# A change to a kernel

A Trainium2 kernel in Tile for eight cores. Each change is traced through the code before it is run; then its result is given, and at the end why.

## The inputs

From the reference program:

~~~python
D_MODEL = 1024
BATCH = 1
SEQ = 512
DEPTH = 2
CTX_LEN = 256
GRID_W = 64
HEAD_DIM = 64
FOURIER_W = 256
FOURIER_GROUPS = 4
ATTN_HEADS = 6
ATTN_KV_HEADS = 2
ATTN_GROUP = ATTN_HEADS // ATTN_KV_HEADS
ATTN_W = ATTN_HEADS * HEAD_DIM
KV_W = ATTN_KV_HEADS * HEAD_DIM
RWKV_HEADS = 6
RWKV_W = RWKV_HEADS * HEAD_DIM
MIX_W = FOURIER_W + ATTN_W + RWKV_W
WINDOW = 128
BLOCK = 128
ROPE_BASE = 10000.0
DECAY_LORA = 64
ICLR_LORA = 64
GATE_LORA = 128
CONV_W = 3
FFN_DIM = 2752
N_MOD = 9
NORM_EPS = 1e-6
GN_EPS = 64e-5
IN_WIDTHS = (FOURIER_W, ATTN_W, KV_W, KV_W, RWKV_W, RWKV_W, RWKV_W, DECAY_LORA, DECAY_LORA, ICLR_LORA, ICLR_LORA, GATE_LORA)
IN_W = FOURIER_W + ATTN_W + 2 * KV_W + 3 * RWKV_W + 2 * DECAY_LORA + 2 * ICLR_LORA + GATE_LORA
kernel_name = 'hybrid_fourier_swa_rwkv7_prefix_dit'
_drawn_inputs = setup_float32
def setup_float32(seed: int = 0) -> dict:
    key = jax.random.key(0)
    ks = jax.random.split(key, 32)
    L, D, F = DEPTH, D_MODEL, FFN_DIM
    f32 = jnp.float32
    def nrm(i, shape, scale):
        return jax.random.normal(ks[i], shape, f32) * scale
    return {
        'x': nrm(0, (BATCH, SEQ, D), 1.0),
        'c': nrm(1, (BATCH, D), 1.0),
        'ctx': nrm(2, (BATCH, CTX_LEN, D), 1.0),
        'c_ctx': nrm(3, (D,), 1.0),
        'mod_w': nrm(4, (L, D, N_MOD * D), 0.5 * D ** -0.5),
        'mod_b': nrm(5, (L, N_MOD * D), 0.02),
        'norm_g': 1.0 + nrm(6, (L, 6, D), 0.05),
        'ffn1_wi': nrm(7, (L, D, 2 * F), D ** -0.5),
        'ffn1_wo': nrm(8, (L, F, D), F ** -0.5),
        'mix_w_in': nrm(9, (L, D, IN_W), D ** -0.5),
        'mix_w_out': nrm(10, (L, MIX_W, D), MIX_W ** -0.5),
        'attn_sink': nrm(11, (L, ATTN_HEADS), 0.5),
        'rwkv_conv': nrm(12, (L, CONV_W, 3 * RWKV_W), 0.2).at[:, CONV_W // 2].add(1.0),
        'rwkv_w0': jax.random.uniform(ks[13], (L, 2, RWKV_W), f32, -6.0, 1.0),
        'rwkv_w2': nrm(14, (L, 2, DECAY_LORA, RWKV_W), 0.1),
        'rwkv_a0': nrm(15, (L, 2, RWKV_W), 0.5),
        'rwkv_a2': nrm(16, (L, 2, ICLR_LORA, RWKV_W), 0.5 * ICLR_LORA ** -0.5),
        'rwkv_g2': nrm(17, (L, GATE_LORA, RWKV_W), GATE_LORA ** -0.5),
        'rwkv_k_k': 0.85 + nrm(18, (L, RWKV_W), 0.05),
        'rwkv_k_a': 1.0 + nrm(19, (L, RWKV_W), 0.05),
        'rwkv_r_k': nrm(20, (L, RWKV_HEADS, HEAD_DIM), 0.1),
        'rwkv_ln_g': 1.0 + nrm(21, (L, RWKV_W), 0.05),
        'rwkv_ln_b': nrm(22, (L, RWKV_W), 0.02),
        'ffn2_wi': nrm(23, (L, D, 2 * F), D ** -0.5),
        'ffn2_wo': nrm(24, (L, F, D), F ** -0.5),
    }
def setup_float32(seed=0):
    import zlib
    import numpy as np
    out = dict(_drawn_inputs(seed))
    spreads = {}
    factors = {'attn_sink': 64.0,
     'rwkv_w2': 4.426,
     'rwkv_k_k': 15.117,
     'rwkv_k_a': 3.852,
     'rwkv_ln_g': 13.609,
     'rwkv_ln_b': 33.991}
    for name, (base, spread) in spreads.items():
        noise = np.random.default_rng([zlib.crc32(name.encode()), seed]).standard_normal(out[name].shape)
        drawn = base * np.exp(spread * noise) if base else spread * noise
        out[name] = jnp.asarray(drawn.astype(out[name].dtype))
    for name, factor in factors.items():
        out[name] = (out[name] * factor).astype(out[name].dtype)
    return out
def setup_inputs():
    return {k: jnp.asarray(v).astype(jnp.bfloat16) for k, v in setup_float32(0).items()}
~~~

## The kernel

This version passes the check below. Parts that the changes do not touch are left out, as marked.

~~~python
import numpy as np
import ml_dtypes
import concourse.bass as bass
from concourse import mybir
from concourse.kernels.custom_comms import mesh
F32 = mybir.dt.float32
BF = mybir.dt.bfloat16
ALU = mybir.AluOpType
ACT = mybir.ActivationFunctionType
AX = mybir.AxisListType
G8 = [list(range(8))]
AXES = ("core_a", "core_b", "hbm")
# ... lines 13 to 31 left out
def _consts():
# ... lines 33 to 36 left out
    same = blk[:, None] == blk[None, :]
    lt = s[:, None] < s[None, :]
    le = s[:, None] <= s[None, :]
    st = [same & lt, same & lt.T]
# ... lines 41 to 62 left out
    pm = np.zeros((128, 128), np.float32)
# ... lines 64 to 66 left out
    rope = np.zeros((8, 128, 2, 2, 96), np.float32)
    for r in range(8):
        ang = np.zeros((128, 96))
        for dd in range(128):
            f = dd % 32
            if f < 16:
                ang[dd, :64] = r * inv[f]
            else:
                ang[dd, :64] = np.arange(64) * inv[f - 16]
        sg = np.where(d % 64 < 32, -1.0, 1.0)[:, None]
        co, si = np.cos(ang), np.sin(ang) * sg
# ... lines 78 to 90 stand in the diff
        ql = np.arange(64) + 64 * r
        qc = np.arange(32) + 32 * r
        for R in range(8):
            kl = np.arange(64) + 64 * R
            kc = np.arange(32) + 32 * R
            th = 2 * np.pi * ((kl[:, None] * ql[None]) % 512) / 512
            df[r, :64, R, 0:64] = np.cos(th) / np.sqrt(512)
            df[r, :64, R, 96:160] = np.sin(th) / np.sqrt(512)
            th = 2 * np.pi * ((kc[:, None] * qc[None]) % 256) / 256
            df[r, 64:, R, 64:96] = np.cos(th) / np.sqrt(256)
            df[r, 64:, R, 160:192] = np.sin(th) / np.sqrt(256)
    c["dft"] = _bf(df.astype(np.float32))
    f = np.arange(64)
    th = 2 * np.pi * ((f[:, None] * f[None]) % 64) / 64
    cd = np.zeros((128, 2, 128))
# ... lines 106 to 108 left out
    c["cd"] = _bf(cd.astype(np.float32))
# ... lines 110 to 120 left out
    K = _Kern(tc, ins, outs)
    K.run()
class _Kern:
    def __init__(self, tc, ins, outs):
        self.tc, self.nc, self.ins, self.outs = tc, tc.nc, ins, outs
        self.flip = 0
    def ps(self, shape, dt=F32, tag="ps"):
        return self.psum.tile(shape, dt, name=tag, tag=tag, bufs={"ps": 5, "at": 2, "atp": 1}[tag])
    def after(self, dma, inst):
        if inst is not None:
            self.tc.add_manual_dep(dma.ins, inst.ins.name, mybir.DependencyInfo(mybir.DependencyClass.Sync, mybir.DependencyReason.DATA), reason="pace")
        return dma
    def load(self, out, in_):
        d = self.nc.sync.dma_start(out=out, in_=in_)
        self.after(d, self.gate)
        return d
    def feed(self, inst, n=1):
        self.gate = inst
# ... lines 139 to 145 left out
    def copy(self, out, in_):
        self.flip ^= 1
        if self.flip:
            self.nc.scalar.copy(out, in_)
        else:
            self.nc.vector.tensor_copy(out, in_)
    def acopy(self, out, in_):
        self.nc.scalar.copy(out, in_)
    def vcopy(self, out, in_):
        self.nc.vector.tensor_copy(out, in_)
    def tt(self, out, a, b, op, eng=None):
        (eng or self.nc.vector).tensor_tensor(out=out, in0=a, in1=b, op=op)
    def stt(self, out, a, s, b, op0, op1):
        self.nc.vector.scalar_tensor_tensor(out=out, in0=a, scalar=s, in1=b, op0=op0, op1=op1)
    def mm(self, out, lhsT, rhs, start=True, stop=True):
        return self.nc.tensor.matmul(out, lhsT, rhs, start=start, stop=stop)
# ... lines 162 to 164 left out
        nc.scalar.activation(tmp, x, ACT.Exp, scale=-1.0)
        nc.scalar.activation(tmp, tmp, ACT.Ln, bias=self.b_one[0:n])
        nc.scalar.activation(out, tmp, ACT.Exp, scale=-1.0)
    def run(self):
        tc, nc, ins = self.tc, self.nc, self.ins
        self.gate = None
# ... lines 171 to 173 left out
        with tc.sbuf_pool(name="cst", bufs=1) as cst, tc.sbuf_pool(name="wts", bufs=2) as wts, \
# ... lines 175 to 178 left out
            with tc.sbuf_pool(name="ffnA", bufs=1, reuse_waits="tile") as p:
                self.rounds([self.ffn_in(0, 0, c, p) for c in range(3)])
                rest = self.ffn(0, 0, p, [], lambda c: self.chain(self.ffn_post(0, 0, c), self.mix_in(0, c)))
                self.drain(rest)
            self.mixer(0)
            with tc.sbuf_pool(name="ffnB", bufs=1, reuse_waits="tile") as p:
# ... lines 185 to 187 left out
                self.drain(rest)
            self.mixer(1)
            with tc.sbuf_pool(name="ffnC", bufs=1, reuse_waits="tile") as p:
                self.rounds([self.chain(self.mix_post(1, c), self.ffn_in(1, 1, c, p)) for c in range(2)])
                rest = self.ffn(1, 1, p, [], lambda c: self.chain(self.ffn_post(1, 1, c), self.final(c, p)))
                self.drain(rest)
# ... lines 194 to 198 left out
    def step(g):
        if g is not None:
            next(g, None)
    @staticmethod
    def drain(gens):
        for g in gens:
            for _ in g:
                pass
# ... lines 207 to 218 left out
    def setup(self):
        tc, nc, ins, cst = self.tc, self.nc, self.ins, self.cst
# ... lines 221 to 224 left out
        C = {}
        mpc = tc.sbuf_pool(name="modp", bufs=1)
        mp = mpc.__enter__()
# ... lines 228 to 249 left out
        self.C = C
        ld("ident")
        self.ident = C["ident"]
# ... lines 253 to 258 left out
        self.b_eps, self.b_gn, self.b_one = bia[:, 0:1], bia[:, 1:2], bia[:, 2:3]
# ... lines 260 to 266 left out
        self.RhT = cst.tile([128, 12, 96], BF, name="RhT")
        nc.gpsimd.memset(self.RhT[:], 0.0)
        self.xs = [cst.tile([128, 8, 32], F32, name="x%d" % c) for c in range(3)]
        pt = self.ps([128, 8, 96], BF)
        for k in range(8):
            nc.tensor.transpose(pt[:, k, :], xt[:, k * 128:(k + 1) * 128], self.ident[0:96, 0:96])
        for c in range(3):
            self.copy(self.xs[c][:], pt[:, :, 32 * c:32 * c + 32])
        pr = self.ps([128, 2, 128], BF)
        for i in range(2):
            nc.tensor.transpose(pr[:, i, :], rows[:, i, :], self.ident[:])
        rT = cst.tile([128, 2, 128], F32, name="rT")
        nc.vector.tensor_copy(rT[:], pr[:])
        self.gT = rT[:, 0, 0:96].rearrange("p (l g k) -> p l g k", l=2, g=6)
        self.mbT = rT[:, 1, 16:34].rearrange("p (l t) -> p l t", l=2)
        self.convT = rT[:, 1, 34:88].rearrange("p (l m) -> p l m", l=2)
        cT = rT[:, 1, 0:16]
        th = cst.tile([128, 16], F32, name="cth")
        self.sigmoid(th[:], cT, th[:])
        scT = self.scT = cst.tile([128, 8, 2], BF, name="scT")
        self.tt(scT[:].rearrange("p k c -> p c k"), th[:].rearrange("p (c k) -> p c k", c=2), cT.rearrange("p (c k) -> p c k", c=2), ALU.mult)
        self.modA = cst.tile([128, L, 3, 8, 2], F32, name="modA")
        self.modB = cst.tile([128, L, 3, 8, 2], F32, name="modB")
# ... lines 290 to 297 stand in the diff
        nc.gpsimd.memset(self.lw2[:], 0.0)
        self.la2 = cst.tile([128, 2, 384], BF, name="la2")
        nc.gpsimd.memset(self.la2[:], 0.0)
# ... lines 301 to 307 stand in the diff
        mpc.__exit__(None, None, None)
        self.ld, self.arrs = ld, arrs
    def mods(self, l, mw, stream):
# ... lines 311 to 318 stand in the diff
        self.msend = nc.vector.tensor_tensor(out=msend[:].rearrange("p (t c) -> p t c", c=2), in0=pm[:],
                                             in1=self.mbT[:, l, :].unsqueeze(2).to_broadcast([128, 9, 2]), op=ALU.add)
        mall = mp.tile([128, 8, 18], F32, name="mall")
        self.gather(mall[:], msend[:], stream)
        mv = mall[:].rearrange("p r f -> p (r f)").rearrange("p (i k c) -> p i k c", i=9, k=8)
        for j in range(3):
            gp = self.gT[:, l, 2 * j, :].unsqueeze(2).to_broadcast([128, 8, 2])
            gq = self.gT[:, l, 2 * j + 1, :].unsqueeze(2).to_broadcast([128, 8, 2])
            self.stt(self.modA[:, l, j], mv[:, 3 * j + 1], 1.0, gp, ALU.add, ALU.mult)
            nc.vector.tensor_copy(self.modB[:, l, j], mv[:, 3 * j])
            self.stt(self.modC[:, l, j], mv[:, 3 * j + 2], 0.5 if j != 1 else 1.0, gq, ALU.mult, ALU.mult)
    def rstd_of(self, c, pieces):
        nc, pool = self.nc, self.nrm
        sq = pool.tile([128, 8, 32], BF, name="nsq%d" % c, tag="nsq%d" % c)
        for k0, h in pieces:
            nc.scalar.activation(sq[:, k0:k0 + h.shape[1], :], h, ACT.Square)
        yield
# ... lines 336 to 352 left out
    def postnorm(self, l, j, c, pieces):
        x = self.xs[c]
        oc = self.nrm.tile([128, 8, 32], F32, name="noc%d" % c, tag="nxa%d" % c)
# ... lines 356 to 367 left out
    def load_ffn(self, l, which):
        nc, ins, pid = self.nc, self.ins, self.pid
        nm = "ffn1" if which == 0 else "ffn2"
# ... lines 371 to 389 left out
    def ffn(self, l, which, p, pend, make_tail):
        tc, nc, ins = self.tc, self.nc, self.ins
# ... lines 392 to 411 left out
        def W(c, d2s):
            for d2 in d2s:
                if d2 == 0:
                    send[c] = p.tile([128, 8, 8, 32], BF, name="send%d" % c)
                po = self.ps([128, 2, 8, 32], tag="at")
# ... lines 417 to 426 left out
        st = self.step
# ... lines 428 to 435 left out
        with tc.manual_schedule(engines={mybir.EngineType.PE}):
            if pend:
# ... lines 438 to 440 left out
                self.drain(pend)
# ... lines 442 to 445 left out
            if n == 3:
# ... lines 447 to 450 left out
                self.drain(t[0:1])
            else:
                st(t[0]); W(1, (0, 1)); st(t[0]); W(1, (2, 3)); st(t[0])
                self.drain(t[0:1])
        return t[1:]
    def ffn_post(self, l, which, c):
        po = self.ps([128, 8, 32])
# ... lines 458 to 461 left out
    def load_mix(self, l):
        src = self.ins["mix_w_in"][l].rearrange("(k p) f -> p k f", p=128)
        def w(k):
            if k == 0:
                self.w_in = self.wmix.tile([128, 8, IN_W], BF, name="w_in", offset=0)
            self.load(self.w_in[:, k], src[:, k])
        return [lambda k=k: w(k) for k in range(8)] + [lambda: self.load_mix_small(l)]
    def load_mix_small(self, l):
        nc, ins = self.nc, self.ins
        for z in range(2):
            self.load(self.lw2[64 * z:64 * z + 64, z, :], ins["rwkv_w2"][l, z])
            self.load(self.la2[64 * z:64 * z + 64, z, :], ins["rwkv_a2"][l, z])
        self.load(self.lb[0:1, 0, :], ins["rwkv_w0"][l:l + 1].rearrange("o z c -> o (z c)"))
        self.load(self.lb[0:1, 1, :], ins["rwkv_a0"][l:l + 1].rearrange("o z c -> o (z c)"))
        g2 = self.wmix.tile([128, 384], BF, name="g2", offset=55296)
        self.load(g2[:], ins["rwkv_g2"][l])
        pr = self.wmix.tile([96, 5, 384], BF, name="prow", offset=56064)
        for i, k in enumerate(("rwkv_k_k", "rwkv_k_a", "rwkv_r_k", "rwkv_ln_g", "rwkv_ln_b")):
            a = ins[k][l:l + 1]
# ... lines 481 to 490 stand in the diff
                                           in1=self.convT[:, l, :].unsqueeze(2).to_broadcast([128, 27, 128]), op=ALU.mult), self.gate)
        self.diag = diag
    def load_wout(self, l):
        wo = self.wmix.tile([128, 8, D], BF, name="w_out", offset=38912)
        src = self.ins["mix_w_out"][l].rearrange("(k p) f -> p k f", p=128)
        for kk in range(2):
            self.load(wo[:, 4 * kk:4 * kk + 4], src[:, 4 * kk:4 * kk + 4])
        self.w_out = wo
    def mixer(self, l):
        tc, nc, C = self.tc, self.nc, self.C
        ident = self.ident
        w = self.w_in
        with tc.sbuf_pool(name="mix%d" % l, bufs=1) as p:
            h = self.hm
            def proj(ps_ap, cols):
                for k in range(8):
                    self.mm(ps_ap, cols(k), h[:, k, 0:96], k == 0, k == 7)
# ... lines 508 to 510 left out
            ball = p.tile([128, 8, 32], BF, name="ball")
# ... lines 512 to 548 left out
            self.mm(pp[:].rearrange("p t q -> p (t q)"), C["perm"][:], qs[:].rearrange("p t q -> p (t q)"))
            qr = p.tile([128, 4, 96], F32, name="qr")
            t2 = p.tile([128, 4, 96], F32, name="qr2")
            rope = C["rope"]
            nc.gpsimd.tensor_tensor(out=qr[:, 0:3], in0=qs[:, 0:3], in1=rope[:, 0, 0:1, :].to_broadcast([128, 3, 96]), op=ALU.mult)
            nc.gpsimd.tensor_tensor(out=qr[:, 3:4], in0=qs[:, 3:4], in1=rope[:, 0, 1:2, :], op=ALU.mult)
            self.tt(t2[:, 0:3], pp[:, 0:3], rope[:, 1, 0:1, :].to_broadcast([128, 3, 96]), ALU.mult)
            self.tt(t2[:, 3:4], pp[:, 3:4], rope[:, 1, 1:2, :], ALU.mult)
            kT = p.tile([128, 96], BF, name="kTs")
            self.tt(kT[:], qr[:, 3], t2[:, 3], ALU.add)
            kall = p.tile([128, 8, 96], BF, name="kall")
            fvall = p.tile([96, 8, 384], BF, name="fvall")
            with tc.collective(replica_groups=G8, shared_outs=[kall[:], fvall[:]], sems=2, stream="kv") as cc:
                s2, s3 = cc.sems
                i2 = cc.remote_dma_broadcast_einops(kall[:], kT[:], remote_sem=s2, repeat="R p f -> S p R f")
                i3 = cc.remote_dma_broadcast_einops(fvall[:], fvs[:], remote_sem=s3, repeat="R p f -> S p R f")
# ... lines 565 to 592 stand in the diff
        pz = self.ps([128, 2, 192], tag="at")
        for ft in range(2):
            for R in range(8):
                self.mm(pz[:, ft, :], fvall[:, R, ft * 128:(ft + 1) * 128], C["dft"][:, R, :], R == 0, R == 7)
        cz = p.tile([128, 2, 192], BF, name="cz")
        nc.scalar.copy(cz[:], pz[:])
        py = self.ps([128, 2, 96], tag="at")
        for ft in range(2):
# ... lines 601 to 660 stand in the diff
        pl = self.ps([128, 3, 96])
        for i, o in enumerate((O_LW, O_LA, O_G)):
            proj(pl[:, i, :], lambda k, o=o: w[:, k, o:o + 128])
        lw_in = p.tile([128, 96], BF, name="lw_in")
        nc.scalar.activation(lw_in[:], pl[:, 0, :], ACT.Tanh)
        la_in = p.tile([128, 96], BF, name="la_in")
        nc.scalar.copy(la_in[:], pl[:, 1, :])
        tg = p.tile([128, 96], F32, name="lg_t")
        nc.scalar.activation(tg[:], pl[:, 2, :], ACT.Tanh, scale=0.5)
        lg_in = p.tile([128, 96], BF, name="lg_in")
        nc.vector.tensor_scalar(out=lg_in[:], in0=tg[:], scalar1=0.5, scalar2=0.5, op0=ALU.mult, op1=ALU.add)
        self.lo = (lw_in, la_in, lg_in)
    def lora_mid(self, p):
        nc = self.nc
        lw_in, la_in, lg_in = self.lo
# ... lines 676 to 688 left out
        cst = -0.5 * float(np.exp(-0.5))
# ... lines 690 to 692 left out
        gate = p.tile([96, 384], BF, name="gate")
        nc.scalar.copy(gate[:], pg[:])
        self.lo = (lw, at_, gate)
    def rwkv_decay(self, p, l):
        nc, C = self.nc, self.C
        pr = self.prow
        lw, at_, gate = self.lo
# ... lines 700 to 723 left out
        Dg = p.tile([128, 12, 64], F32, name="Dg")
# ... lines 725 to 742 left out
        self.dec = (Pin, Pex, naP, Pinv, naE, Pend, gate, Dg)
    def rwkv_conv(self, p, zp):
        tc, nc, C = self.tc, self.nc, self.C
        ident = self.ident
        id96 = ident[0:96, 0:96]
        pr = self.prow
        Pin, Pex, naP, mP, naE, mE, gate, Dg = self.dec
        diag = self.diag
        rkv = p.tile([96, 3, 384], BF, name="rkv")
        for q in (1, 0, 2):
            pc = self.ps([96, 384])
            for t3 in range(3):
                t = q * 3 + t3
                for j in range(3):
                    self.gate = self.mm(pc[0:64, t3 * 128:(t3 + 1) * 128], zp[:, t, j:j + 64], diag[:, j * 9 + t, :], j == 0, j == 2)
                for j in range(3):
# ... lines 759 to 764 stand in the diff
        id96 = ident[0:96, 0:96]
# ... lines 766 to 772 stand in the diff
        nc.scalar.activation(sq[:], kkr[:], ACT.Square)
        ss = p.tile([96, 6], F32, name="kkss")
        nc.vector.tensor_reduce(out=ss[:], in_=sq[:].rearrange("p (h d) -> p h d", h=6), axis=AX.X, op=ALU.add)
        nc.vector.tensor_scalar(out=ss[:], in0=ss[:], scalar1=1e-24, scalar2=None, op0=ALU.max)
        rn = p.tile([96, 6], F32, name="kkrn")
        nc.gpsimd.tensor_tensor(out=rn[:], in0=ss[:], in1=self.nhalf[0:96, 0:1].to_broadcast([96, 6]), op=ALU.pow)
        def v2(t):
            return t.rearrange("p (z c) -> p z c", z=2)
        def bz(t):
            return t.unsqueeze(1).to_broadcast([96, 2, 384])
        at = p.tile([96, 768], BF, name="at")
        rt = p.tile([96, 768], BF, name="rt")
        bt = p.tile([96, 768], BF, name="bt")
        kt = p.tile([96, 768], BF, name="kt")
        self.tt(v2(kt[:]), bz(k), v2(mP[:]), ALU.mult)
        self.tt(v2(rt[:]), bz(r), v2(Pin[:]), ALU.mult)
        kkn = p.tile([96, 384], BF, name="kkn")
        self.stt(kkn[:].rearrange("p (h d) -> p h d", h=6), kkr[:].rearrange("p (h d) -> p h d", h=6), -1.0,
                 rn[:].unsqueeze(2).to_broadcast([96, 6, 64]), ALU.mult, ALU.mult)
# ... lines 792 to 796 left out
        for src, dst in ((kt, kTt), (rt, 1), (at, 0), (bt, bT)):
            pt = self.ps([128, 6, 96], BF)
# ... lines 799 to 808 left out
        bend = p.tile([96, 768], BF, name="bend", tag="b")
        kend = p.tile([96, 768], BF, name="kend", tag="kd")
        self.tt(v2(bend[:]), bz(kkn[:]), v2(naE[:]), ALU.mult)
        self.tt(v2(kend[:]), bz(k), v2(mE[:]), ALU.mult)
        S = self.wmix.tile([96, 12, 4, 96], BF, name="S", offset=0)
        mk = C["mask"]
        for qi, lt in ((0, bT), (1, kTt)):
            for j in range(6):
                z = j // 3
                pc = self.ps([96, 2, 2, 96])
                self.mm(pc[:].rearrange("p e q t -> p e (q t)"), lt[:, j, :], arT[:, :, j, :])
                self.tt(S[:, 2 * j:2 * j + 2, 2 * qi, :], pc[:, :, 0, :], mk[:, z:z + 1, 0:96].to_broadcast([96, 2, 96]), ALU.mult)
                nc.scalar.copy(S[:, 2 * j:2 * j + 2, 2 * qi + 1, :], pc[:, :, 1, :])
        lev = C["lev"]
        def xt(nm, o):
            return self.wmix.tile([96, 12, 96], BF, name=nm, tag=nm, offset=o, bufs=2)
        def levmul(out, i, eng):
            for z in range(2):
                us = slice(6 * z, 6 * z + 6)
                r = eng.tensor_tensor(out=out[:, us, :], in0=S[:, us, 0, :], in1=lev[:, i, z:z + 1, :].to_broadcast([96, 6, 96]), op=ALU.mult)
            return r
        XT = xt("XT", 18432)
        levmul(XT, 0, nc.vector)
        self.tt(XT[:], XT[:], id96.unsqueeze(1).to_broadcast([96, 12, 96]), ALU.add)
        LTs = []
        for i in range(1, 6):
# ... lines 835 to 840 stand in the diff
            for u in range(6):
                nc.tensor.transpose(pt[:, u, :], XT[:, 6 * g + u, :], id96)
            self.copy(X[:, 6 * g:6 * g + 6, :], pt[:])
        LV = p.tile([96, 12, 64], BF, name="LV", tag="Pin")
        for i in range(1, 6):
            last = i == 5
            Gp = xt("Gp", 13824)
            XTn = xt("XT", 18432)
            Xn = None if last else xt("X", 23040)
            for g in range(3):
                us = slice(4 * g, 4 * g + 4)
                pc = self.ps([96, 4, 96])
                for u in range(4):
                    self.mm(pc[:, u, :], LTs[i - 1][:, 4 * g + u, :], X[:, 4 * g + u, :])
                self.tt(Gp[:, us, :], pc[:], id96.unsqueeze(1).to_broadcast([96, 4, 96]), ALU.add)
            for g in range(3):
                us = slice(4 * g, 4 * g + 4)
                if not last:
                    pa = self.ps([96, 4, 96])
                    for u in range(4):
                        self.mm(pa[:, u, :], XT[:, 4 * g + u, :], Gp[:, 4 * g + u, :])
                    self.acopy(Xn[:, us, :], pa[:])
                pb = self.ps([96, 4, 96])
                for u in range(4):
                    self.mm(pb[:, u, :], Gp[:, 4 * g + u, :], XT[:, 4 * g + u, :])
                if g == 1:
                    self.vcopy(XTn[:, us, :], pb[:])
                else:
                    self.acopy(XTn[:, us, :], pb[:])
            X, XT = Xn, XTn
            if i == 2:
                for g in range(2):
                    pc = self.ps([96, 6, 64])
# ... lines 874 to 879 stand in the diff
            for uu in range(4):
                u = 4 * g + uu
                self.mm(pc[:, uu, 0, :], XT[:, u, :], at[:, u * 64:u * 64 + 64])
                self.mm(pc[:, uu, 1, :], XT[:, u, :], LV[:, u, :])
            self.copy(WU[:, 4 * g:4 * g + 4], pc[:])
        mbs = self.mbs
        pcs = [self.ps([128, 3, 2, 64]) for _ in range(4)]
        for o, rs in ((slice(0, 64), slice(0, 64)), (slice(64, 128), slice(64, 96))):
            for zg in range(4):
                for hh in range(3):
                    hd = 3 * (zg % 2) + hh
                    u = 6 * (zg // 2) + hd
                    us = slice(u * 64, u * 64 + 64)
                    self.mm(pcs[zg][o, hh, 0, :], WU[rs, u, 0, :], bend[rs, us])
                    self.mm(pcs[zg][o, hh, 1, :], bend[rs, us], WU[rs, u, 1, :], True, False)
                    self.mm(pcs[zg][o, hh, 1, :], kend[rs, us], v[rs, hd * 64:hd * 64 + 64], False, True)
        for zg in range(4):
            z, g = zg // 2, zg % 2
            self.tt(mbs[:, 3 * g:3 * g + 3, z, 0:64], pcs[zg][:, :, 0, :], Dg[:, 6 * z + 3 * g:6 * z + 3 * g + 3, :], ALU.add)
# ... lines 899 to 915 stand in the diff
        for g in range(3):
            pc = self.ps([128, 4, 96])
            for uu in range(4):
                u = 4 * g + uu
                us = slice(u * 64, u * 64 + 64)
                for o, ts in ((slice(0, 64), slice(0, 64)), (slice(64, 128), slice(64, 96))):
                    self.mm(pc[o, uu, ts], WU[:, u, 0, :], S[:, u, 1, ts], True, False)
                    self.mm(pc[o, uu, ts], rt[:, us], ident[0:96, ts], False, True)
            nc.scalar.copy(RhT[0:64, 4 * g:4 * g + 4, 0:64], pc[0:64, :, 0:64])
            nc.scalar.copy(RhT[64:128, 4 * g:4 * g + 4, 64:96], pc[64:128, :, 64:96])
        ya = self.ya = self.ps([96, 384])
        for hd in range(6):
            hs = slice(hd * 64, hd * 64 + 64)
            for z in range(2):
                u = 6 * z + hd
                nc.tensor.matmul(ya[:, hs], S[:, u, 1, :], WU[:, u, 1, :], start=hd == 0 and z == 0, stop=False, skip_group_check=True)
                nc.tensor.matmul(ya[:, hs], S[:, u, 3, :], v[:, hs], start=False, stop=False, skip_group_check=True)
# ... lines 933 to 937 left out
        for i in range(15):
            ctx = i < 8
            ii = i % 8
            src = slice(64, 128) if ctx else slice(0, 64)
            dst = slice(64, 128) if i < 7 else slice(0, 64)
            for z in range(2):
                R = ii if z == 0 else 7 - ii
                Rn = (i + 1) % 8 if z == 0 else 7 - (i + 1) % 8
                pc = self.ps([128, 64])
                self.mm(pc[dst, :], ident[src, src], mv[src, R, z, 64:128], True, False)
                m = self.mm(pc[dst, :], mv[src, R, z, 0:64], Zs[src, R, z, :], False, True)
                nc.vector.tensor_copy(Zs[dst, Rn, z, :], pc[dst, :])
                if i == 0 and z == 0:
                    self.gate = m
            self.step(att)
        Zr = self.Zr = self.wmix.tile([128, 8, 128], BF, name="Zr", offset=36864)
        self.a2a(Zr[:], Zs[:].rearrange("p r z f -> p r (z f)"), "mb")
        self.drain([att])
    def bonus(self, p):
        nc = self.nc
        pr = self.prow
# ... lines 959 to 1007 stand in the diff
        nc.scalar.copy(mixT[:, 5:8, :], pt[:])
    def final(self, c, p):
        nc = self.nc
        xb = p.tile([128, 8, 32], BF, name="xb%d" % c)
        nc.vector.tensor_copy(xb[:], self.xs[c][:])
        pt = self.ps([32, 8, 128], BF)
        for k in range(8):
            nc.tensor.transpose(pt[:, k, :], xb[:, k, :], self.ident[:])
        xo = p.tile([32, 1024], BF, name="xo%d" % c)
        nc.scalar.copy(xo[:], pt[:].rearrange("p k f -> p (k f)"))
# ... lines 1018 to 1020 left out
        yield
~~~

## The check

Each version is built for the chip and then run in the instruction-level simulator with its race detector on. The run must end, and the outputs must be finite and agree with the reference within bounds. A version can fail by a data race, a semaphore race, a deadlock, NaN or inf, wrong values, a read of memory that it has not written, or a refusal by the build. The simulator fills memory that was never written with NaN and refuses most reads of bytes that still belong to an earlier tile. Tile gives a tile its slot at its first write; tiles of one tag take their slots in the order in which the code first writes them, while other ready work may be reordered; a deadlock over slots is found when the kernel is built. The race detector takes semaphore waits and drains, with what follows from them, as order. Queue order serves between TensorE's matmuls and transposes, except in the row-tile case below; on another engine it does not order a compute instruction's write after an earlier compute instruction's read, whatever the distance. It also counts as data races, when nothing orders them, two engines on one PSUM bank and 32-partition quadrant, reads included; two matmuls from different row tiles of one tiling mode into one bank and quadrant; and two Pool instructions in which different Q7 cores both read or both write the same 16 partitions, the cores being counted from each operand's start partition. A wait on an engine's compute instruction covers its earlier compute instructions. Most reads of SBUF or PSUM bytes last written under another tensor's name are refused, padding included.

## Change 1, to the kernel above

~~~diff
--- before.py
+++ after.py
@@ -78,13 +78,13 @@
         rope[r, :, 0, 0], rope[r, :, 0, 1] = co * 0.125, co
         rope[r, :, 1, 0], rope[r, :, 1, 1] = si * 0.125, si
     c["rope"] = rope
-    am = np.zeros((8, 96, 8, 96), np.float32)
+    am = np.zeros((8, 128, 8, 96), np.float32)
     for r in range(8):
         q = np.arange(64) + 64 * r
         for R in range(8):
             k = np.arange(64) + 64 * R
             am[r, :64, R, :64] = np.where(np.abs(q[:, None] - k[None]) <= 128, 0.0, -1e30)
-            am[r, 64:, R, :64] = -1e30
+        am[r, 64:] = am[r, :64]
     c["amask"] = _bf(am)
     df = np.zeros((8, 96, 8, 192), np.float64)
     for r in range(8):
@@ -290,8 +290,10 @@
         self.modC = cst.tile([128, L, 3, 8, 2], F32, name="modC")
         self.arT = cst.tile([128, 2, 6, 192], BF, name="arT")
         nc.gpsimd.memset(self.arT[:], 0.0)
-        self.qz = cst.tile([128, 2, 3, 96], BF, name="qz")
-        nc.gpsimd.memset(self.qz[:], 0.0)
+        self.qzl = cst.tile([128, 3, 2, 64], BF, name="qzl")
+        nc.gpsimd.memset(self.qzl[:], 0.0)
+        self.qzc = cst.tile([128, 2, 3, 32], BF, name="qzc")
+        nc.gpsimd.memset(self.qzc[:], 0.0)
         self.mbs = cst.tile([128, 8, 2, 128], BF, name="mbs")
         nc.gpsimd.memset(self.mbs[:], 0.0)
         self.lw2 = cst.tile([128, 2, 384], BF, name="lw2")
@@ -301,7 +303,7 @@
         self.lb = cst.tile([128, 2, 768], BF, name="lb")
         nc.gpsimd.memset(self.lb[:], 0.0)
         self.lq += self.load_ffn(0, 0)
-        self.mods(0, mp.tile([128, 8, 1152], BF, name="mw0"), "mods0")
+        self.drain([self.mods(0, mp.tile([128, 8, 1152], BF, name="mw0"), "mods0")])
         self.feed(None, 2)
         self.feed(self.msend, 3)
         self.gate = None
@@ -311,8 +313,11 @@
         nc, ins, mp = self.nc, self.ins, self.nrm
         for kk in range(4):
             self.load(mw[:, kk * 2:kk * 2 + 2, :], ins["mod_w"][l].rearrange("(k p) f -> p k f", p=128)[:, kk * 2:kk * 2 + 2, :])
+        yield
         pm = self.ps([128, 9, 2])
         for k in range(8):
+            if k == 4:
+                yield
             for t in range(9):
                 nc.tensor.matmul(pm[:, t, :], mw[:, k, t * 128:(t + 1) * 128], self.scT[:, k, :], start=k == 0 and t == 0, stop=k == 7, skip_group_check=True)
         msend = mp.tile([128, 18], F32, name="msend")
@@ -481,10 +486,14 @@
             if k == "rwkv_r_k":
                 a = a.rearrange("o h d -> o (h d)")
             self.load(pr[:, i, :], a.to_broadcast([96, 384]))
-        sk = self.wmix.tile([96, 6], BF, name="sink", offset=59904)
-        self.load(sk[:], ins["attn_sink"][l:l + 1].to_broadcast([96, 6]))
-        skf = self.wmix.tile([96, 6], F32, name="sinkf", offset=59936)
-        nc.vector.tensor_copy(skf[:], sk[:])
+        sk = self.wmix.tile([128, 6], BF, name="sink", offset=59904)
+        self.load(sk[:], ins["attn_sink"][l:l + 1].to_broadcast([128, 6]))
+        skf = self.wmix.tile([128, 5], F32, name="sinkf", offset=59936)
+        nc.gpsimd.memset(skf[96:128, 3:5], 0.0)
+        for e in range(2):
+            nc.gpsimd.tensor_copy(skf[64 * e:64 * e + 64, 0:3], sk[64 * e:64 * e + 64, e::2])
+        for t in range(3):
+            nc.gpsimd.tensor_copy(skf[32 * t:32 * t + 32, 3:5], sk[32 * t:32 * t + 32, t::3])
         self.g2, self.prow, self.sink = g2, pr, skf
         diag = self.wmix.tile([128, 27, 128], BF, name="diag", offset=38912)
         self.after(nc.gpsimd.tensor_tensor(out=diag[:], in0=self.ident[:].unsqueeze(1).to_broadcast([128, 27, 128]),
@@ -565,28 +574,38 @@
                 cc.wait_inc(s2, i2, acquire=[kall[:]])
                 cc.wait_inc(s3, i3, acquire=[fvall[:]])
             lo, hi = slice(0, 64), slice(64, 128)
-            self.tt(self.qz[lo, 0, 0:3:2], qr[lo, 0:2], t2[lo, 0:2], ALU.add)
-            self.tt(self.qz[lo, 0, 1], qr[hi, 0], t2[hi, 0], ALU.add)
-            self.tt(self.qz[hi, 1, 0:3:2], qr[hi, 1:3], t2[hi, 1:3], ALU.add)
-            self.tt(self.qz[hi, 1, 1], qr[lo, 2], t2[lo, 2], ALU.add)
+            ql, qc = self.qzl, self.qzc
+            for dl, dc, a, ts in ((ql[lo, 0:2, 0], qc[lo, 0, 0:3:2], lo, slice(0, 2)), (ql[lo, 0:1, 1], qc[lo, 0, 1:2], hi, slice(0, 1)),
+                                  (ql[hi, 1:3, 1], qc[hi, 1, 0:3:2], hi, slice(1, 3)), (ql[hi, 2:3, 0], qc[hi, 1, 1:2], lo, slice(2, 3))):
+                self.tt(dl, qr[a, ts, 0:64], t2[a, ts, 0:64], ALU.add)
+                if l == 0:
+                    self.tt(dc, qr[a, ts, 64:96], t2[a, ts, 64:96], ALU.add, nc.gpsimd)
             mixT = p.tile([128, 8, 96], BF, name="mixT")
             self.rwkv_a(p, l)
             self.fourier(p, fvall, mixT)
             with tc.manual_schedule(engines={mybir.EngineType.PE, mybir.EngineType.DVE, mybir.EngineType.Activation}):
-                self.rwkv_b(p, l, self.attention(p, kall, fvall, mixT))
-            self.bonus(p)
-            self.halves = [self.ps([128, 4, 96], tag="at") for i in range(2)]
-            self.out_proj(mixT, range(0, 5))
-            if l == 0:
-                self.mods(1, self.wmix.tile([128, 8, 1152], BF, name="mw1", offset=9216), "mods1")
-            self.rwkv_c(p, l, mixT)
-            self.out_proj(mixT, range(5, 8))
-    def out_proj(self, mixT, fts):
-        for i in range(2):
+                self.rwkv_wu(p)
+                self.rwkv_b(p, l, self.attention(p, l, kall, fvall, mixT))
+                self.halves = [self.ps([128, 4, 96], tag="at") for i in range(2)]
+                n = 96 if l == 0 else 64
+                self.out_proj(mixT, range(0, 5), (0,), n)
+                if l == 0:
+                    mods = self.mods(1, self.wmix.tile([128, 8, 1152], BF, name="mw1", offset=9216), "mods1")
+                    self.step(mods)
+                self.rwkv_ya()
+                self.out_proj(mixT, range(0, 5), (1,), n)
+                if l == 0:
+                    self.step(mods)
+                self.rwkv_c(p, l, mixT)
+                self.out_proj(mixT, range(5, 8), (0, 1), n)
+                if l == 0:
+                    self.drain([mods])
+    def out_proj(self, mixT, fts, halves, n):
+        for i in halves:
             for d4 in range(4):
                 dt = 4 * i + d4
                 for ft in fts:
-                    self.nc.tensor.matmul(self.halves[i][:, d4, :], self.w_out[:, ft, dt * 128:(dt + 1) * 128], mixT[:, ft, :],
+                    self.nc.tensor.matmul(self.halves[i][:, d4, 0:n], self.w_out[:, ft, dt * 128:(dt + 1) * 128], mixT[:, ft, 0:n],
                                           start=ft == 0 and d4 == 0, stop=ft == 7, skip_group_check=True)
     def fourier(self, p, fvall, mixT):
         nc, C = self.nc, self.C
@@ -601,60 +620,99 @@
             self.mm(py[:, ft, :], C["cd"][:, 0, :], cz[:, ft, 0:96], True, False)
             self.mm(py[:, ft, :], C["cd"][:, 1, :], cz[:, ft, 96:192], False, True)
         nc.scalar.copy(mixT[:, 0:2, :], py[:])
-    def attention(self, p, kall, fvall, mixT):
+    def attention(self, p, l, kall, fvall, mixT):
         nc, C = self.nc, self.C
-        id96 = self.ident[0:96, 0:96]
-        sm = p.tile([96, 6], F32, name="asm")
-        den = p.tile([96, 6], F32, name="aden")
-        po = self.ps([96, 6, 64], tag="atp")
+        ident = self.ident
+        po = self.ps([128, 512], tag="atp")
+        pol = po[:, 0:384].rearrange("p (j f) -> p j f", j=3)
+        poc = po[0:96, 384:512].rearrange("p (g f) -> p g f", g=2)
         am = C["amask"]
-        es = p.tile([96, 6], F32, name="aes")
-        ss, ee, mm_, eTs = {}, {}, {}, {}
-        def S(hh):
-            kv, t = hh // 3, hh % 3
-            s = ss[hh] = p.tile([96, 768], F32, name="asc", tag="t%d" % (1 + hh % 2))
-            mx = mm_[hh] = p.tile([96, 3], F32, name="amx", bufs=2)
+        nm = p.tile([128, 5], F32, name="anm")
+        sm = p.tile([128, 5], F32, name="asm")
+        es = p.tile([128, 5], F32, name="aes")
+        ee, eTs = {}, {}
+        for t in (nm, sm):
+            nc.gpsimd.memset(t[96:128, 3:5], 1.0)
+        def S(j):
+            s = p.tile([128, 768], F32, name="asc", tag="t%d" % (1 + j % 2))
+            mx = p.tile([128, 2], F32, name="amx", bufs=2)
             for i in range(2):
-                ps = self.ps([96, 384], tag="at")
-                self.mm(ps[:], self.qz[:, kv, t, :], kall[:, 4 * i:4 * i + 4, :].rearrange("p r t -> p (r t)"))
+                ps = self.ps([128, 384], tag="at")
+                self.mm(ps[:], self.qzl[:, j].rearrange("p e t -> p (e t)"), kall[:, 4 * i:4 * i + 4, :].rearrange("p r t -> p (r t)"))
                 nc.vector.tensor_tensor_reduce(out=s[:, i * 384:(i + 1) * 384], in0=ps[:], in1=am[:, 4 * i:4 * i + 4, :].rearrange("p r t -> p (r t)"),
-                                               scale=1.0, scalar=self.sink[:, hh:hh + 1] if i == 0 else mx[:, 0:1], op0=ALU.add, op1=ALU.max,
+                                               scale=1.0, scalar=self.sink[:, j:j + 1] if i == 0 else mx[:, 0:1], op0=ALU.add, op1=ALU.max,
                                                accum_out=mx[:, i:i + 1])
                 if i == 0:
                     yield
-            nc.vector.tensor_scalar(out=mx[:, 2:3], in0=mx[:, 1:2], scalar1=-1.0, scalar2=None, op0=ALU.mult)
-            e = ee[hh] = p.tile([96, 768], BF, name="aE", bufs=2)
-            nc.scalar.activation(e[:], s[:], ACT.Exp, bias=mx[:, 2:3], accum_out=sm[:, hh:hh + 1])
-            nc.scalar.activation(es[:, hh:hh + 1], self.sink[:, hh:hh + 1], ACT.Exp, bias=mx[:, 2:3])
+            nc.vector.tensor_scalar(out=nm[:, j:j + 1], in0=mx[:, 1:2], scalar1=-1.0, scalar2=None, op0=ALU.mult)
+            e = ee[j] = p.tile([128, 768], BF, name="aE", bufs=2)
+            nc.scalar.activation(e[:], s[:], ACT.Exp, bias=nm[:, j:j + 1], accum_out=sm[:, j:j + 1])
             yield
-        def T(hh):
+        def T(j):
+            pe = self.ps([96, 8, 128], BF)
+            for R in range(8):
+                nc.tensor.transpose(pe[:, R, :], ee[j][:, R * 96:(R + 1) * 96], ident[:])
+            eTs[j] = p.tile([96, 8, 128], BF, name="aET", bufs=2)
+            nc.scalar.copy(eTs[j][:], pe[:])
+            yield
+        def V(j):
+            a, b = ((0, 64), (0, 128), (64, 128))[j]
+            for R in range(8):
+                self.mm(pol[:, j, a:b], eTs[j][:, R, :], fvall[:, R, 256 + a:256 + b], R == 0, R == 7)
+            yield
+        def CS(g):
+            ps = self.ps([96, 256], tag="at")
+            self.mm(ps[:].rearrange("p (r t) -> p r t", r=8), self.qzc[:, g].rearrange("p e t -> p (e t)"), kall[:, :, 64:96])
+            mx = p.tile([96, 2], F32, name="acx", bufs=2)
+            nc.vector.tensor_reduce(out=mx[:, 0:1], in_=ps[:], axis=AX.X, op=ALU.max)
+            nc.vector.tensor_scalar(out=nm[0:96, 3 + g:4 + g], in0=mx[:, 0:1], scalar1=self.sink[0:96, 3 + g:4 + g], scalar2=-1.0, op0=ALU.max, op1=ALU.mult)
+            e = ee[3 + g] = p.tile([96, 256], BF, name="acE", tag=("ball", "halo0")[g])
+            nc.scalar.activation(e[:], ps[:], ACT.Exp, bias=nm[0:96, 3 + g:4 + g], accum_out=sm[0:96, 3 + g:4 + g])
+            yield
+        def CT(g):
             pe = self.ps([96, 8, 96], BF)
             for R in range(8):
-                nc.tensor.transpose(pe[:, R, :], ee[hh][:, R * 96:(R + 1) * 96], id96)
-            eTs[hh] = p.tile([96, 8, 96], BF, name="aET", bufs=2)
-            nc.scalar.copy(eTs[hh][:], pe[:])
+                nc.tensor.transpose(pe[64:96, R, :], ee[3 + g][:, R * 32:(R + 1) * 32], ident[0:96, 0:96])
+            eTs[3 + g] = p.tile([96, 8, 96], BF, name="acT", tag=("bt", "kt")[g])
+            nc.scalar.copy(eTs[3 + g][64:96], pe[64:96])
             yield
-        def V(hh):
-            kv = hh // 3
+        def CV(g):
             for R in range(8):
-                self.mm(po[:, hh, :], eTs[hh][:, R, :], fvall[:, R, 256 + 64 * kv:256 + 64 * kv + 64], R == 0, R == 7)
+                self.mm(poc[:, g, :], eTs[3 + g][64:96, R, :], fvall[64:96, R, 256 + 64 * g:320 + 64 * g], R == 0, R == 7)
             yield
-        yield from S(0)
-        yield from S(1)
-        for hh in range(6):
-            yield from T(hh)
-            if hh + 2 < 6:
-                yield from S(hh + 2)
-            yield from V(hh)
-        self.tt(den[:], sm[:], es[:], ALU.add)
-        rd = p.tile([96, 6], F32, name="ard")
-        nc.vector.reciprocal(rd[:], den[:])
-        o = p.tile([96, 384], BF, name="ao")
-        self.tt(o[:].rearrange("p (h d) -> p h d", h=6), po[:], rd[:].unsqueeze(2).to_broadcast([96, 6, 64]), ALU.mult)
-        pt = self.ps([128, 3, 96], BF, tag="at")
-        for t in range(3):
-            nc.tensor.transpose(pt[:, t, :], o[:, t * 128:(t + 1) * 128], id96)
-        nc.scalar.copy(mixT[:, 2:5, :], pt[:])
+        n = 5 if l == 0 else 3
+        order = [S(0), S(1), T(0), S(2), V(0), T(1), CS(0), V(1), T(2), CS(1), V(2), CT(0), CT(1), CV(0), CV(1)]
+        if l == 1:
+            order = [S(0), S(1), T(0), S(2), V(0), T(1), V(1), T(2), V(2)]
+        for g in order:
+            yield from g
+        self.tt(es[:, 0:n], self.sink[:, 0:n], nm[:, 0:n], ALU.add)
+        nc.scalar.activation(es[:, 0:n], es[:, 0:n], ACT.Exp)
+        self.tt(es[:, 0:n], es[:, 0:n], sm[:, 0:n], ALU.add)
+        rd = p.tile([128, 5], F32, name="ard")
+        nc.vector.reciprocal(rd[:, 0:n], es[:, 0:n])
+        yield
+        o = p.tile([128, 3, 64], BF, name="ao")
+        for a, j, hs, fs in ((0, 0, slice(0, 2), slice(0, 64)), (0, 2, slice(2, 3), slice(64, 128)),
+                             (64, 0, slice(0, 1), slice(0, 64)), (64, 1, slice(1, 3), slice(64, 128))):
+            k = hs.stop - hs.start
+            self.tt(o[a:a + 64, hs, :], pol[a:a + 64, hs, fs], rd[a:a + 64, hs].unsqueeze(2).to_broadcast([64, k, 64]), ALU.mult)
+        if l == 0:
+            oc = p.tile([96, 2, 64], BF, name="aoc")
+            self.tt(oc[:], poc, rd[0:96, 3:5].unsqueeze(2).to_broadcast([96, 2, 64]), ALU.mult)
+        yield
+        pt = self.ps([128, 3, 96], BF)
+        for e in range(2):
+            es_ = slice(64 * e, 64 * e + 64)
+            for j in range(3):
+                nc.tensor.transpose(pt[es_, j, 0:64], o[es_, j, :], ident[es_, es_])
+        if l == 0:
+            for hh in range(6):
+                g, t = hh // 3, hh % 3
+                ts = slice(32 * t, 32 * t + 32)
+                nc.tensor.transpose(pt[64 * (hh % 2):64 * (hh % 2) + 64, hh // 2, 64:96], oc[ts, g, :], ident[ts, ts])
+        q = 96 if l == 0 else 64
+        nc.scalar.copy(mixT[:, 2:5, 0:q], pt[:, :, 0:q])
     def lora_in(self, p, proj):
         nc = self.nc
         w = self.w_in
@@ -759,6 +817,12 @@
                     self.mm(pc[64:96, t3 * 128:(t3 + 1) * 128], zp[:, t, 66 + j:66 + j + 32], diag[:, j * 9 + t, :], j == 0, j == 2)
             nc.scalar.copy(rkv[:, q, :], pc[:])
         self.rkv = rkv
+        v = rkv[:, 2, :].rearrange("p (h d) -> p h d", h=6)
+        vm = p.tile([96, 6], F32, name="vm")
+        nc.vector.tensor_reduce(out=vm[:], in_=v, axis=AX.X, op=ALU.add)
+        nc.vector.tensor_scalar(out=vm[:], in0=vm[:], scalar1=1.0 / 64, scalar2=None, op0=ALU.mult)
+        vc = self.vc = p.tile([96, 384], BF, name="vc")
+        self.tt(vc[:].rearrange("p (h d) -> p h d", h=6), v, vm[:].unsqueeze(2).to_broadcast([96, 6, 64]), ALU.subtract, nc.gpsimd)
     def rwkv_a(self, p, l):
         tc, nc, C = self.tc, self.nc, self.C
         ident = self.ident
@@ -766,7 +830,7 @@
         pr = self.prow
         Pin, Pex, naP, mP, naE, mE, gate, Dg = self.dec
         rkv = self.rkv
-        r, k, v = rkv[:, 0, :], rkv[:, 1, :], rkv[:, 2, :]
+        r, k, v = rkv[:, 0, :], rkv[:, 1, :], self.vc
         kkr = p.tile([96, 384], F32, name="kkr")
         self.tt(kkr[:], k, pr[:, 0, :], ALU.mult)
         sq = p.tile([96, 384], F32, name="kksq")
@@ -835,6 +899,10 @@
             LT = p.tile([96, 12, 96], BF, name="LT%d" % i) if i in (3, 4) else xt("LT", 9216)
             LTs.append(LT)
             self.last_lt = levmul(LT, i, nc.vector if i == 1 else nc.gpsimd)
+        for q in (1, 3):
+            for z in range(2):
+                us = slice(6 * z, 6 * z + 6)
+                self.last_q = self.after(nc.gpsimd.tensor_tensor(out=S[:, us, q, :], in0=S[:, us, q, :], in1=mk[:, z:z + 1, 96:192].to_broadcast([96, 6, 96]), op=ALU.mult), self.last_lt)
         X = xt("X", 23040)
         for g in range(2):
             pt = self.ps([96, 6, 96], BF)
@@ -874,6 +942,13 @@
                     for u in range(6):
                         self.mm(pc[:, u, :], S[:, 6 * g + u, 2, :], v[:, u * 64:u * 64 + 64])
                     self.copy(LV[:, 6 * g:6 * g + 6, :], pc[:])
+        self.ra = (S, XT, at, LV, bend, kend, rt)
+        self.bonus(p)
+    def rwkv_wu(self, p):
+        nc = self.nc
+        S, XT, at, LV, bend, kend, rt = self.ra
+        v = self.vc
+        Dg = self.dec[7]
         WU = self.wmix.tile([96, 12, 2, 64], BF, name="WU", offset=27648)
         for g in range(3):
             pc = self.ps([96, 4, 2, 64])
@@ -899,17 +974,12 @@
             nc.scalar.copy(mbs[:, 3 * g:3 * g + 3, z, 64:128], pcs[zg][:, :, 1, :])
         mbr = self.wmix.tile([128, 8, 256], BF, name="mbr", offset=30720)
         self.a2a(mbr[:], mbs[:].rearrange("p s z f -> p s (z f)"), "mb")
-        self.rw = (S, WU, rt, rkv, mbr)
+        self.rw = (S, WU, rt, mbr)
     def rwkv_b(self, p, l, att):
         tc, nc, C = self.tc, self.nc, self.C
         ident = self.ident
-        S, WU, rt, rkv, mbr = self.rw
-        v = rkv[:, 2, :]
-        mk = C["mask"]
-        for q in (1, 3):
-            for z in range(2):
-                us = slice(6 * z, 6 * z + 6)
-                self.after(nc.gpsimd.tensor_tensor(out=S[:, us, q, :], in0=S[:, us, q, :], in1=mk[:, z:z + 1, 96:192].to_broadcast([96, 6, 96]), op=ALU.mult), self.last_lt)
+        S, WU, rt, mbr = self.rw
+        v = self.vc
         for _ in range(4):
             self.step(att)
         RhT = self.RhT
@@ -959,49 +1029,41 @@
         gate = self.dec[6]
         rkv = self.rkv
         r, k, v = rkv[:, 0, :], rkv[:, 1, :], rkv[:, 2, :]
+        eng = nc.gpsimd
         rk = p.tile([96, 384], F32, name="rk", tag="kkr")
-        self.tt(rk[:], r, k, ALU.mult)
-        self.tt(rk[:], rk[:], pr[:, 2, :], ALU.mult)
+        self.after(eng.tensor_tensor(out=rk[:], in0=r, in1=k, op=ALU.mult), self.last_q)
+        self.tt(rk[:], rk[:], pr[:, 2, :], ALU.mult, eng)
         rs = p.tile([96, 6], F32, name="rks")
         nc.vector.tensor_reduce(out=rs[:], in_=rk[:].rearrange("p (h d) -> p h d", h=6), axis=AX.X, op=ALU.add)
+        lg = p.tile([96, 384], F32, name="lgg", tag="qr2")
+        self.tt(lg[:], pr[:, 3, :], gate[:], ALU.mult, eng)
         bg = p.tile([96, 384], F32, name="bg", tag="qr")
-        self.tt(bg[:].rearrange("p (h d) -> p h d", h=6), v.rearrange("p (h d) -> p h d", h=6), rs[:].unsqueeze(2).to_broadcast([96, 6, 64]), ALU.mult)
-        self.tt(bg[:], bg[:], pr[:, 4, :], ALU.add)
-        self.tt(bg[:], bg[:], gate[:], ALU.mult)
-        lg = p.tile([96, 384], F32, name="lgg", tag="qr2")
-        self.tt(lg[:], pr[:, 3, :], gate[:], ALU.mult)
+        self.tt(bg[:].rearrange("p (h d) -> p h d", h=6), v.rearrange("p (h d) -> p h d", h=6), rs[:].unsqueeze(2).to_broadcast([96, 6, 64]), ALU.mult, eng)
+        self.tt(bg[:], bg[:], pr[:, 4, :], ALU.add, eng)
+        self.tt(bg[:], bg[:], gate[:], ALU.mult, eng)
         self.ro = (lg, bg)
-    def rwkv_c(self, p, l, mixT):
-        nc = self.nc
-        lg, bg = self.ro
-        ya, Zr = self.ya, self.Zr
-        id96 = self.ident[0:96, 0:96]
+    def rwkv_ya(self):
         for hd in range(6):
             hs = slice(hd * 64, hd * 64 + 64)
             for z in range(2):
                 u = 6 * z + hd
-                nc.tensor.matmul(ya[:, hs], self.RhT[:, u, :], Zr[:, hd, z * 64:z * 64 + 64], start=False, stop=z == 1, skip_group_check=True)
-        yv = ya[:].rearrange("p (h d) -> p h d", h=6)
-        def hb(t):
-            return t.unsqueeze(2).to_broadcast([96, 6, 64])
+                self.nc.tensor.matmul(self.ya[:, hs], self.RhT[:, u, :], self.Zr[:, hd, z * 64:z * 64 + 64], start=False, stop=z == 1, skip_group_check=True)
+    def rwkv_c(self, p, l, mixT):
+        nc = self.nc
+        lg, bg = self.ro
+        ya = self.ya
+        id96 = self.ident[0:96, 0:96]
         y2 = p.tile([96, 6, 64], F32, name="y2", tag="t1")
-        nc.scalar.activation(y2[:], yv, ACT.Square)
-        st = p.tile([96, 4, 6], F32, name="yst")
-        nc.vector.tensor_reduce(out=st[:, 0], in_=yv, axis=AX.X, op=ALU.add)
-        nc.vector.tensor_scalar(out=st[:, 1], in0=st[:, 0], scalar1=1.0 / 64, scalar2=None, op0=ALU.mult)
-        nc.vector.tensor_reduce(out=st[:, 2], in_=y2[:], axis=AX.X, op=ALU.add)
-        self.tt(st[:, 3], st[:, 1], st[:, 1], ALU.mult)
-        self.stt(st[:, 2], st[:, 2], 1.0 / 64, st[:, 3], ALU.mult, ALU.subtract)
-        nc.vector.tensor_scalar(out=st[:, 2], in0=st[:, 2], scalar1=0.0, scalar2=None, op0=ALU.max)
-        nc.scalar.activation(st[:, 2], st[:, 2], ACT.Ln, bias=self.b_gn[0:96])
-        nc.scalar.activation(st[:, 3], st[:, 2], ACT.Exp, scale=-0.5)
+        nc.scalar.activation(y2[:].rearrange("p h d -> p (h d)"), ya[:], ACT.Square)
         y = p.tile([96, 6, 64], F32, name="y", tag="kksq")
-        yf = y[:].rearrange("p h d -> p (h d)")
-        self.tt(y[:], yv, hb(st[:, 1]), ALU.subtract)
-        self.tt(yf, yf, lg[:], ALU.mult)
-        self.tt(y[:], y[:], hb(st[:, 3]), ALU.mult)
+        self.tt(y[:].rearrange("p h d -> p (h d)"), ya[:], lg[:], ALU.mult)
+        st = p.tile([96, 3, 6], F32, name="yst")
+        nc.vector.tensor_reduce(out=st[:, 0], in_=y2[:], axis=AX.X, op=ALU.add)
+        nc.scalar.activation(st[:, 1], st[:, 0], ACT.Ln, bias=self.b_gn[0:96], scale=1.0 / 64)
+        nc.scalar.activation(st[:, 2], st[:, 1], ACT.Exp, scale=-0.5)
+        self.tt(y[:], y[:], st[:, 2].unsqueeze(2).to_broadcast([96, 6, 64]), ALU.mult)
         o = p.tile([96, 384], BF, name="yo")
-        self.tt(o[:], yf, bg[:], ALU.add)
+        self.tt(o[:], y[:].rearrange("p h d -> p (h d)"), bg[:], ALU.add)
         pt = self.ps([128, 3, 96], BF)
         for t in range(3):
             nc.tensor.transpose(pt[:, t, :], o[:, t * 128:(t + 1) * 128], id96)
~~~

### Trace

1. The diff, hunk by hunk.
- `am` goes from 96 to 128 rows; the upper 64 copy the lower.
- `qz` splits into `qzl` [128,3,2,64] and `qzc` [128,2,3,32], both zeroed.
- `mods` becomes a generator with two yields; setup drains it.
- `sk` has 128 rows; `skf` is [128,5] at 59936, written by a Pool memset and five Pool copies.
- `mixer`: new query adds, `rwkv_wu`, `out_proj` in halves with width `n`, more code under manual schedule.
- `attention`: three local tiles of 128 rows, two context tiles, one `atp` bank `po`, new final transposes into a `ps` bank.
- `rwkv_conv` adds `vm` and `vc`; `v` becomes `vc` in the scan.
- The S masks (q 1 and 3) move into `rwkv_a`; `bonus`, apart from its `tensor_reduce`, moves to Pool at the end of `rwkv_a`.
- `rwkv_ya` is split out; `rwkv_c` loses its mean.

2. Mask and queries. Local row 64e+t of tile j is head 2j+e at token t, so the mask must repeat per 64 rows, which `am[r, 64:] = am[r, :64]` does; columns 64:96 stay 0. Since `qr[lo,t]` is head 2t and `qr[hi,t]` head 2t+1, `ql[lo,0:2,0]` gets heads 0 and 2, `ql[lo,0:1,1]` head 1, `ql[hi,1:3,1]` heads 3 and 5, `ql[hi,2:3,0]` head 4. KV head 0 owns heads 0 to 2 in the low partitions. The halves not written are zero from the memset. For `qc`, head 3g+t sits at rows 32t. Both layouts agree with the matmuls.

3. Sink. `sk[..., e::2]` gives heads e, e+2, e+4 for j=0..2; `sk[..., t::3]` gives heads t and t+3 for g=0,1. Rows 96:128 of columns 3:5 are memset, so `es[:, 0:n]` reads no unwritten byte there; `nm` and `sm` get the same memset. `sk` ends at 59916 and `skf` at 59956, clear of each other.

4. Do the Pool copies conflict? The copy for e=0 starts at partition 0, so its core 2 reads `sk[32:48]`; the copy for t=1 starts at 32, so core 0 reads those partitions, and both touch column 4. They write disjoint columns (0:3 and 3:5), so no RAW, WAR or WAW dependency on `skf` forms between them. The detector counts two Pool reads by different cores of the same 16 partitions. This remains a possible data race.

5. PSUM bank `po`. `V(0)` writes columns 0:64 of j=0, `V(1)` all 128 of j=1, `V(2)` columns 64:128 of j=2. Each R==0 start clears bits across the bank, but the previous group has finished and its data stay. `poc` uses columns 384:512, 128 fp32, so the bank totals 2048 bytes. `CV` contracts rows 64:96 only, always row tile 64, while `V` contracts 96 rows from 0 in the full-height mode. One mode never meets two row tiles here. The reads into `o` take j 0:2 columns 0:64 and j=2 columns 64:128 for low rows, j=0 columns 0:64 and j 1:3 columns 64:128 for high rows: all written.

6. `CT`: `pe[64:96, R, :]` is written from [96,32] blocks with K=96, a single row tile, and only 64:96 is copied and read. `acT` is 1536 bytes like `bt` and `kt`, whose own reads end in `rwkv_a`.

7. The final transposes in `attention`. First pair: `nc.tensor.transpose(pt[es_, j, 0:64], o[es_, j, :], ident[es_, es_])`. For e=0, row tile 0 writes partitions 0:64; for e=1, row tile 64 writes 64:128. Different quadrants, so they do not meet.

8. Second set, at l=0: `nc.tensor.transpose(pt[64 * (hh % 2):64 * (hh % 2) + 64, hh // 2, 64:96], oc[ts, g, :], ident[ts, ts])` with `ts = slice(32 * t, 32 * t + 32)`. By hand:
- hh=0: t=0, rows 0:32, output partitions 0:64.
- hh=1: t=1, rows 32:64, output 64:128.
- hh=2: t=2, rows 64:96, output 0:64.
- hh=3: t=0, rows 0:32, output 64:128.
- hh=4: t=1, rows 32:64, output 0:64.
- hh=5: t=2, rows 64:96, output 64:128.
All have K=32 and 64 output columns, so one tiling mode. `pt` is [128,3,96] bf16, 576 bytes, one bank. Thus hh=0, 2 and 4 write quadrants 0 and 1 of one bank from row tiles 0, 64 and 32; hh=1, 3 and 5 do the same in quadrants 2 and 3.

9. Does anything order them? All six read `oc`, made by a single vector multiply, and have disjoint outputs; nothing waits between hh=0 and hh=2. The manual schedule fixes only PE queue order. The Trainium skill's PSUM page says different row tiles may not access one bank at once and that software must synchronise them; its measurement has such pairs raising a collision or giving silently wrong sums. Queue order does not serve across row tiles of one tiling mode in one bank and quadrant in the check either. The old code had one [96,128] transpose per t, a single row tile. This one stands as a fault.

10. Is it reached? l=0 runs first, and `self.drain([att])` runs the generator to its end, so every core issues all six.

11. Remaining places. `vc` removes the head mean of v; the scan is linear along the value dimension, so y has mean zero and `mean(y²)` is the variance; `bonus` keeps raw v. `pcs` holds four of five `ps` slots before `ya` is taken. Later at most two of `ya`, `pm` and the transpose tile are held at once, and both `at` slots can stay with `halves`. No slot cycle appears.

12. At l=1, `mixT` columns 64:96 of 2:5 are unwritten, and `out_proj` reads only 0:64. `mix_post(1, c)` runs for c of 0 and 1; its body is left out. Pool operands in `bonus` are all SBUF. `RhT`, `Zr` and `ya` keep their names and writers.

13. Weighing. Values and shapes hold up. The build has no printed reason to refuse. The transposes of step 8 put different row tiles of one mode into one bank and quadrant with no wait, on every schedule at l=0; the shared Pool reads of `sk` in step 4 come earlier in the run but are less certain. Both lead the same way: the forecast is a data race.

Verdict before the run: it fails with a data race (chance of passing: 8 in 100).

### Result

The version failed with a data race.

~~~text
concourse.bass_interp.WorkerRaceCondition: Worker process crashed during simulation: 1 (exit code 1), 2 (exit code 1), 3 (exit code 1), 4 (exit code 1), 5 (exit code 1), 6 (exit code 1), 7 (exit code 1), 8 (exit code 1)
Worker 1 raised bass_rust.PsumBankConflict: PSUM bank conflict (core 0): PE WRITE(ps_2246) and the earlier PE WRITE(ps_2246) both use PSUM bank 3, partitions 0-31, and nothing orders them: the earlier instruction is PE instruction #2362 and engine PE is only synchronized with PE instructions through #2348. PSUM collision: two Tensor Engine matmuls from different row tiles (stationary operands at SBUF partitions 0 and 64, tiling mode 32x64) write the same PSUM bank quadrant (partitions 0-63 and 0-63) without ordering. The PE array runs different row tiles of one tiling mode concurrently; on trn [cut]
Prior Instruction I-2253 :  PE Matmult out=[dt.bfloat16@ps_2246_set+64:[[288, 64], [1, 32]]] in=[dt.bfloat16@c_ident_125_set:[[128, 32], [1, 32]], dt.bfloat16@aoc_2244_set:[[128, 32], [1, 64]]] start_tensor_calc=True stop_tensor_calc=True is_transpose=True tile_size=(32, 64) tile_position=(0, 0) ldweights=False  layer=timed_kernel
Current Instruction I-2255 :  PE Matmult out=[dt.bfloat16@ps_2246_set+160:[[288, 64], [1, 32]]] in=[dt.bfloat16@c_ident_125_set+8256:[[128, 32], [1, 32]], dt.bfloat16@aoc_2244_set+8192:[[128, 32], [1, 64]]] start_tensor_calc=True stop_tensor_calc=True is_transpose=True tile_size=(32, 64) tile_position=(64, 0) ldweights=False  layer=timed_kernel
Prior Instruction Traceback:
File "kernel.py", line 122, in kernel
K.run()
File "kernel.py", line 183, in run
self.mixer(0)
File "kernel.py", line 588, in mixer
self.rwkv_b(p, l, self.attention(p, l, kall, fvall, mixT))
~~~

## Trying a fix

Steps 8 and 9 found it: I-2253 is hh=0 at tile_position (0, 0), I-2255 hh=2 at (64, 0), both 32x64, writing `ps_2246` in bank 3, partitions 0-63. One repair is to give all context transposes one row tile; contracting all 96 rows of `oc` does, without another bank.

~~~diff
--- before.py
+++ after.py
@@ -702,16 +702,20 @@
             self.tt(oc[:], poc, rd[0:96, 3:5].unsqueeze(2).to_broadcast([96, 2, 64]), ALU.mult)
         yield
-        pt = self.ps([128, 3, 96], BF)
+        pt = self.ps([128, 384], BF)
+        ptl = pt[:, 0:192].rearrange("p (j t) -> p j t", j=3)
+        ptc = pt[:, 192:384].rearrange("p (h t) -> p h t", h=6)
         for e in range(2):
             es_ = slice(64 * e, 64 * e + 64)
             for j in range(3):
-                nc.tensor.transpose(pt[es_, j, 0:64], o[es_, j, :], ident[es_, es_])
+                nc.tensor.transpose(ptl[es_, j, :], o[es_, j, :], ident[es_, es_])
         if l == 0:
-            for hh in range(6):
-                g, t = hh // 3, hh % 3
-                ts = slice(32 * t, 32 * t + 32)
-                nc.tensor.transpose(pt[64 * (hh % 2):64 * (hh % 2) + 64, hh // 2, 64:96], oc[ts, g, :], ident[ts, ts])
-        q = 96 if l == 0 else 64
-        nc.scalar.copy(mixT[:, 2:5, 0:q], pt[:, :, 0:q])
+            for e in range(2):
+                for g in range(2):
+                    nc.tensor.transpose(pt[64 * e:64 * e + 64, 192 + 96 * g:288 + 96 * g], oc[:, g, :], ident[0:96, 0:96])
+        nc.scalar.copy(mixT[:, 2:5, 0:64], ptl)
+        if l == 0:
+            for e in range(2):
+                es_ = slice(64 * e, 64 * e + 64)
+                nc.scalar.copy(mixT[es_, 2:5, 64:96], ptc[es_, e::2, :])
     def lora_in(self, p, proj):
         nc = self.nc
~~~

Each context transpose contracts 96 rows from partition 0, so no second row tile of its mode writes the bank. Column 192 + 96g + 32t is 192 + 32hh, so `e::2` picks the heads of parity e. The tile takes 768 bytes of one bank and adds no slot. The local transposes use another tiling mode, as before. The remaining risk is a fault the first one hid: the Pool copies of step 4 at layer 1, or the rest of layer 1, which the failed run had not reached. Chance of passing: 77 in 100.

The patched version passed the check.

The run confirms that contracting all 96 rows of `oc` clears the conflict and that the columns picked by `e::2` are right; it was not run on a chip. The patch cures the fault: each context transpose uses one row tile. It gives up the single copy into `mixT` at l=0, now three, and transposes columns that are never copied. The risks named in the forecast, the copies of step 4 and layer 1, did not come true.

## Why change 1 failed

The rule that decides the case is in the message and on the Trainium skill's PSUM page: different row tiles of one tiling mode may not write one bank and quadrant unordered. Before the change, each final transpose contracted all 96 rows, so one row tile wrote the bank. A chip would likely go wrong too: the page measured error 1004 or silently wrong sums for matmul writes of this pattern; these transposes were not run there.

The trace in hindsight. The forecast was right, by the reported cause: steps 8 and 9 hold.

Step 4's doubt, "This remains a possible data race", did not come true in the check, though its geometry is right. `e=0` reads `sk[0:64]` and `t=1` reads `sk[32:64]`, so different cores do both read partitions 32-63. The patched version keeps those copies and passed, so the check found no race there; what orders the two copies, if anything, is not in the printed lines.

Step 11, "`pcs` holds four of five `ps` slots before `ya` is taken", is sound. Step 12 rested on the left-out `mix_post` body.

To carry over. When a change transposes or multiplies row slices with different start partitions into one PSUM bank, list each instruction's row tile, tiling mode, bank and output quadrants. Two that share mode, bank and a quadrant but not the row tile need a wait or an explicit drain between them, since queue order does not separate them.
